# A change to a kernel

A Trainium2 kernel in raw Bass. Each change is traced through the code before it is run; then its result is given, and at the end why.

## The inputs

From the reference program:

~~~python
D_MODEL = 1024
BATCH = 1
SEQ = 256
DEPTH = 1
CHUNK = 64
Q_BLOCK = 128
EPS = 1e-6
DIFF_HEADS = 8
DIFF_DH = 64
DIFF_W = DIFF_HEADS * 2 * DIFF_DH
CH_HEADS = 8
CH_DH = 64
CH_W = CH_HEADS * CH_DH
CH_LEFT = 8
REL_CLIP = 128
PEER_HEADS = 8
PEER_NKEYS = 128
PEER_NEXP = PEER_NKEYS * PEER_NKEYS
PEER_DKEY = 128
PEER_TOPK = 16
PEER_BLOCK = 128
IN_SIZES = (DIFF_W, DIFF_W, DIFF_W, CH_W, CH_W, CH_W, D_MODEL, D_MODEL)
IN_COLS = sum(IN_SIZES)
IN_SPLITS = tuple(int(s) for s in np.cumsum(IN_SIZES)[:-1])
D_MIX = D_MODEL
D_LRU = D_MIX // 2
LRU_BLOCKS = 8
LRU_BLOCK = D_LRU // LRU_BLOCKS
CONV_WIDTH = 4
LRU_C = 8.0
N_HEADS = 8
N_KV_HEADS = 2
GQA_GROUP = N_HEADS // N_KV_HEADS
HEAD_DIM = (D_MIX - D_LRU) // N_HEADS
D_ATTN = N_HEADS * HEAD_DIM
WINDOW = 128
BLOCK_Q = 128
D_FF = 2816
RMS_EPS = 1e-6
D_IN = 2 * D_LRU + (N_HEADS + 2 * N_KV_HEADS) * HEAD_DIM
MASK_VALUE = -1e30
_drawn_inputs = setup_inputs
def setup_inputs(seed=0):
    out = dict(first_inputs(seed))
    for name, value in second_inputs(seed + 1).items():
        if name != "x":
            out[name + "_2"] = value
    return out
def setup_inputs(seed=0):
    import zlib
    import numpy as np
    out = dict(_drawn_inputs(seed))
    spreads = {}
    factors = {'b_gate': 8.0,
     'diff_lk1': 2.829,
     'diff_lq2': 2.92,
     'diff_subln_w': 4.194,
     'chunk_rel_bias': 5.658,
     'norm2_w': 8.0,
     'peer_wq': 2.976,
     'peer_keys': 2.977,
     'peer_u': 3.327,
     'peer_v': 2.956,
     'conv_b_2': 3.366,
     'b_rg_2': 42.749,
     'b_ig_2': 22.072,
     'sinks_2': 2.871,
     'ffn2_post_g_2': 3.737}
    for name, (base, spread) in spreads.items():
        noise = np.random.default_rng([zlib.crc32(name.encode()), seed]).standard_normal(out[name].shape)
        drawn = base * np.exp(spread * noise) if base else spread * noise
        out[name] = __import__('jax').numpy.asarray(drawn.astype(out[name].dtype))
    for name, factor in factors.items():
        out[name] = (out[name] * factor).astype(out[name].dtype)
    return out
~~~

## The kernel

This version passes the check below. Parts that the changes do not touch are left out, as marked.

~~~python
import numpy as np
import concourse.bass as bass
import concourse.mybir as mybir
from contextlib import ExitStack
F32 = mybir.dt.float32
F32R = mybir.dt.float32r
BF16 = mybir.dt.bfloat16
I32 = mybir.dt.int32
U32 = mybir.dt.uint32
ALU = mybir.AluOpType
ACT = mybir.ActivationFunctionType
AX = mybir.AxisListType
P = 128
T = 256
TT = T // P
D = 1024
KD = D // P
EPS = 1e-6
HEADS = 8
SUB = 64
PEER_H, NKEY, TOPK = 8, 128, 16
D_FF = 2816
FT = D_FF // P
LT = 4
CONV = 4
MASKED = -1e30
LAM_INIT = 0.8 - 0.6
CW = 2048
RAW = 2
RING = 4
# ... lines 31 to 34 left out
CH = {}
NCH = 0
for _name, _n in _sizes:
    CH[_name] = NCH
# ... lines 39 to 42 left out
UN = {}
_n0 = 0
for _name, _n in _usizes:
    UN[_name] = _n0
    _n0 += _n
TAILS = ("out", "pv", "dn1", "wo", "dn2")
R_OF = {"out": 0, "pv": 3, "dn1": 8, "wo": 11, "dn2": 14}
HALF = D // 2
# ... lines 51 to 63 left out
def build_program(nc, A, out):
    ctx = ExitStack()
    with ctx:
        def sem(name):
            return ctx.enter_context(nc.semaphore(name))
        def sb(name, shape, dt=F32, at=ctx):
            return at.enter_context(nc.sbuf_tensor(name, shape, dt))
        raw = sb("raw", [P, RAW, CW])
        wh = sb("wh", [P, RING, CW], F32R)
        wl = sb("wl", [P, RING, CW], F32R)
        resid = sb("resid", [P, TT, D])
        sb("shift_x", [P, 48])
        xh = sb("xh", [P, KD, T], F32R)
        xl = sb("xl", [P, KD, T], F32R)
        wb = sb("wb", [P, D])
        wcol = sb("wcol", [P, len(PRE), KD])
        rt = sb("rt", [P, T])
        dg = sb("dg", [P, TT, P])
        ones = sb("ones", [P, P])
        ident = sb("ident", [P, P])
# ... lines 84 to 93 left out
        ssq = sb("ssq", [P, 8])
        var = sb("var", [P, 8])
        nw_i = sb("nw_i", [P, 8], I32)
        nw_a = sb("nw_a", [P, 8])
        nw_b = sb("nw_b", [P, 8])
        rstd = sb("rstd", [P, 8])
# ... lines 100 to 125 left out
        qkT = sb("qkT", [P, 24, T], at=st2)
# ... lines 127 to 174 left out
        y_again = sb("y_again", [P, TT, D], at=st)
        junk_again = sb("junk_again", [P, D], at=st)
# ... lines 177 to 181 left out
        fg = sb("fg", [P, 2, 2, T], at=st1)
# ... lines 183 to 191 left out
        xc = sb("xc", [P, LT, T], at=st1)
        gr = sb("gr", [P, LT, T], at=st1)
        gi = sb("gi", [P, LT, T], at=st1)
        la = sb("la", [P, LT, T], at=st1)
# ... lines 196 to 200 left out
        o2 = sb("o2", [P, TT, 4, P], at=st1)
# ... lines 202 to 210 left out
        hidden = nc.dram_tensor("hidden", (NKEY // 2, P, 2 * T), F32, kind="Internal").ap()
        gates = nc.dram_tensor("gates", (NKEY // 2, P, 2 * T), F32, kind="Internal").ap()
        acc = ctx.enter_context(nc.psum_tensor("acc", [P, 4, 512], F32))
        ub = ctx.enter_context(nc.psum_tensor("ub", [P, 2, 512], F32))
        mb = ctx.enter_context(nc.psum_tensor("mb", [P, 2, 512], F32))
        def turned(k, u):
            bank = (mb[:, 0, :], mb[:, 1, :], ub[:, 1 - u % 2, :], acc[:, 0, :], acc[:, 1, :])
            at = k % 2 * T if k >= 2 else 0
            return bank[k if k < 2 else k // 2 + 1][:, at:at + T]
# ... lines 220 to 226 left out
        w_low = sem("w_low")
        c_done = sem("c_done")
        u_free = sem("u_free")
        c_read = sem("c_read")
        n_ps = sem("n_ps")
# ... lines 232 to 246 left out
        r_ok = sem("r_ok")
# ... lines 248 to 262 left out
        ap_ok = sem("ap_ok")
        old_in = sem("old_in")
# ... lines 265 to 270 left out
        at_d = sem("at_d")
# ... lines 272 to 319 left out
        yl_ok = sem("yl_ok")
        ss_ps = sem("ss_ps")
        ss_sb = sem("ss_sb")
# ... lines 323 to 328 stand in the diff
            stream = A["wstream"]
            for tt in range(TT):
                sp.dma_start(resid[:, tt, :], A["x"][tt * P:tt * P + P, :]).then_inc(x_in[tt], 16)
# ... lines 332 to 334 left out
            def load(c, slot):
                sp.wait_ge(w_low, c - RAW + 1)
                sp.dma_start(raw[:, slot, :],
                             stream[bass.ds(c, 1)].rearrange("a p n -> p (a n)")).then_inc(raw_in[slot], 16)
# ... lines 339 to 344 left out
            for n, (tt, lo, hi) in enumerate(((0, 0, D), (1, 0, HALF), (1, HALF, D))):
                sp.wait_ge(r_ok, R_OF["dn2"] + n + 1)
                sp.dma_start(out[tt * P:tt * P + P, lo:hi], resid[:, tt, lo:hi]).then_inc(x_out, 16)
            sp.wait_ge(x_out, 48)
        @block.gpsimd
        def _(pool):
            def load_wb(n):
# ... lines 352 to 355 left out
                pool.dma_start(wb[:, 0:w], a.to_broadcast([P, w])).then_inc(wb_in, 16)
            pool.dma_start(wcol[:, :, :], A["wcols"]).then_inc(col_in, 16)
            pool.memset(ident[:, :], 0.0).then_inc(pool_c, 1)
# ... lines 359 to 366 left out
            pool.wait_ge(c_done, 2)
# ... lines 368 to 394 left out
            def load(n, k):
                pool.wait_ge(a_l, n - 3)
                pool.sem_inc(pool_go, 1)
                pool.dma_start(hid[:, k, :, :].rearrange("p a b -> p (a b)"),
                               hidden[bass.ds(n, 1)].rearrange("a p n -> p (a n)")).then_inc(fetch[k], 16)
# ... lines 400 to 469 left out
        def _(act):
            def split(c, slot):
# ... lines 472 to 478 left out
            def ahead(c):
                if isinstance(c, int) and c + AHEAD < NCH:
                    split(c + AHEAD, (c + AHEAD) % RING)
            def ahead_at(c, cmod):
                split(c + AHEAD, (cmod + AHEAD) % RING)
# ... lines 484 to 498 left out
            def square(src, scratch, col, scale=1.0):
                if nsq[0]:
                    act.wait_ge(sq_ok, nsq[0])
                act.activation(scratch[:, 0:src.shape[1]], src, ACT.Square, scale=scale,
                               accum_out=ssq[:, col:col + 1]).then_inc(sq_ok, 1)
# ... lines 504 to 550 left out
            def attention(count, n0, sb_, pb_, pt_, mx_, r_, rr_, blocks_of, out_of, beside, sink=False):
                def exps(n):
# ... lines 553 to 555 left out
                    for r in range(2):
                        act.activation(pb_[:, b, r, 0:nk], sb_[:, b, r, 0:nk], ACT.Exp,
                                       bias=mx_[:, b, r:r + 1], scale=-1.0,
                                       accum_out=r_[:, b, r:r + 1]).then_inc(at_ex, 1)
# ... lines 560 to 567 left out
                def output(n):
                    act.wait_ge(at_o, n0 + n + 1)
                    parts, dst = out_of(n)
# ... lines 571 to 574 left out
                    last.then_inc(at_d, 1)
# ... lines 576 to 590 left out
            def gate_bias(g):
                act.wait_ge(u_free, 2 + UN["gate"] + g + 1)
# ... lines 593 to 607 left out
            act.wait_ge(r_ok, R_OF["out"] + 1)
            square(resid_of(0), junk, 0)
            for n in range(2):
                act.wait_ge(r_ok, R_OF["out"] + 2 + n)
                square(resid[:, 1, n * HALF:n * HALF + HALF], junk, 1 + n)
# ... lines 613 to 622 stand in the diff
                for s in range(2):
                    last = act.copy(sc12[:, tt, 4 * k:4 * k + 4, s, :],
                                    acc[:, 2 * k + s, :].rearrange("p (a b) -> p a b", a=4))
                last.then_inc(sk_sb, 1)
            CU, CV = CH["pu"], CH["pv"]
            def hidden_step(n, nmod):
                ahead_at(n + CU, CU + nmod)
                act.wait_ge(c_done, n + (CU + 1))
# ... lines 631 to 634 left out
            for n in range(TOPK_U):
                hidden_step(n, n)
                for tt in range(TT):
# ... lines 638 to 640 left out
                    if n == min(16 * tt + 17, TOPK_U - 1):
# ... lines 642 to 644 left out
                        act.copy(gT[:, 0, tt * P:tt * P + P], mb[:, tt, 2 * P:3 * P]).then_inc(ix_sb, 1)
# ... lines 646 to 662 left out
            def high_step(n, nmod):
                act.wait_ge(hd_m, n + 1)
                if not isinstance(n, int) or n >= 2:
                    act.wait_ge(c_done, n + (CV - 1))
# ... lines 667 to 681 left out
            def ffn(gu, dn, nf, w, stage):
# ... lines 683 to 687 left out
                C, U = CH[gu], UN[gu]
                if stage != "pv":
                    ahead(C - 1)
                normed(w, UN[gu])
                if stage != "pv":
                    square_resid(stage, 0, junk_again)
                square_resid(stage, 1, junk_again)
                if stage == "pv":
# ... lines 696 to 712 stand in the diff
                        act.wait_ge(ls_z, 1)
                        act.activation(lsg[:, 1, :], lsg[:, 0, :], ACT.Exp).then_inc(ls_e, 1)
                    if stage == "pv" and c == CH[dn] + 4:
                        act.wait_ge(ls_z, 2)
                        act.activation(lsg[:, 3, :], lsg[:, 2, :], ACT.Ln).then_inc(ls_e, 1)
                square_acc(dn, junk_again)
# ... lines 719 to 723 left out
            CI, UI, CO = CH["in2"], UN["in2"], CH["wo"]
            def first_tap(t):
                act.wait_ge(u_free, 2 + UI + t // 2 + 1)
# ... lines 727 to 736 left out
            act.wait_ge(c_done, CI + 3)
# ... lines 738 to 769 left out
                    high_out(2)
            attention(8, 24, s2_sb, p2_sb, p2T, smx2, rs2, rr2, lambda n: 2 * (1 + n % 2),
                      lambda n: (2, o2[:, n % 2, n // 2, :]), beside=lru_beside, sink=True)
# ... lines 773 to 793 stand in the diff
            ffn("gu2", "dn2", 22, 4, "wo")
        @block.vector
        def _(v):
            steps = [0]
            def link(ins):
                steps[0] += 1
                ins.then_inc(dve, 1)
                v.wait_ge(dve, steps[0])
            def low(c, slot):
                v.wait_ge(w_high, c + 1)
                v.tensor_tensor(wl[:, slot, :], raw[:, slot % RAW, :], wh[:, slot, :].bitcast(F32),
                                ALU.subtract).then_inc(w_low, 1)
            def ahead(c):
                if c + AHEAD < NCH:
                    low(c + AHEAD, (c + AHEAD) % RING)
            def ahead_at(c, cmod):
                low(c + AHEAD, (cmod + AHEAD) % RING)
# ... lines 811 to 813 left out
            def rsqrt(dst, src, ti, ta, tb):
                guess(dst, src, ti)
                link(v.tensor_tensor(tb, dst, dst, ALU.mult))
                link(v.tensor_tensor(ta, tb, src, ALU.mult))
                link(v.scalar_tensor_tensor(tb, ta, 10.0 / 3.0, ta, ALU.subtract, ALU.mult))
                link(v.scalar_tensor_tensor(dst, tb, 5.0, dst, ALU.add, ALU.mult))
                link(v.tensor_tensor(tb, dst, dst, ALU.mult))
                link(v.tensor_tensor(ta, tb, src, ALU.mult))
                link(v.scalar_tensor_tensor(dst, ta, 64.0 / 3.0, dst, ALU.subtract, ALU.mult))
# ... lines 823 to 828 stand in the diff
                    link(ins)
                guess(rstd[:, w], var[:, w], nw_i[:, w])
                by_square()
                link(v.scalar_tensor_tensor(nw_b[:, w], nw_a[:, w], 10.0 / 3.0, nw_a[:, w], ALU.subtract, ALU.mult))
                link(v.scalar_tensor_tensor(rstd[:, w], nw_b[:, w], 5.0, rstd[:, w], ALU.add, ALU.mult))
# ... lines 834 to 872 left out
                spread_root()
            def scale_row():
                nsc[0] += 1
# ... lines 876 to 882 stand in the diff
                nr[0] += 1
                ins.then_inc(r_ok, 1)
            def half(n):
                return slice(n * HALF, n * HALF + HALF)
            def both_halves():
                link(v.tensor_tensor(ssq[:, 1:2], ssq[:, 1:2], ssq[:, 2:3], ALU.add))
            nol = [0]
            def apply_root(tt):
                v.tensor_scalar(dg[:, tt, :], ident[:, :], rstd[:, tt:tt + 1], None, ALU.mult).then_inc(ap_ok, 1)
            def add_norm_late(scratch, factor=1.0):
# ... lines 893 to 900 left out
                v.tensor_tensor(scratch[:, 1, half(0)], acc[:, 2, :], wb[:, half(0)], ALU.mult)
                squares(1)
                both_halves()
                v.tensor_tensor(scratch[:, 1, half(1)], acc[:, 3, :], wb[:, half(1)], ALU.mult).then_inc(wb_used, 1)
                mean(1, 2, factor=factor)
# ... lines 906 to 915 stand in the diff
                v.wait_ge(r_ok, nr[0])
            def add_norm(stage, scratch, factor=1.0):
                weights()
                squares(1)
                link(v.tensor_tensor(scratch[:, 0, :], acc_of(0), wb[:, :], ALU.mult))
# ... lines 921 to 927 left out
                v.tensor_tensor(scratch[:, 1, half(1)], acc[:, 3, :], wb[:, half(1)], ALU.mult).then_inc(wb_used, 1)
# ... lines 929 to 935 left out
                v.wait_ge(r_ok, nr[0])
            def add_first(stage):
                v.wait_ge(a_half, 2 * TAILS.index(stage) + 1)
                next_resid(v.tensor_tensor(resid[:, 0, :], resid[:, 0, :], acc_of(0), ALU.add))
            def add_half(stage, n):
                if n == 0:
                    v.wait_ge(a_half, 2 * TAILS.index(stage) + 2)
                else:
                    v.wait_ge(c_done, CH[stage] + dict(_sizes)[stage])
# ... lines 945 to 958 left out
            normed(0, UN["qkd"], range(2, KD))
            v.wait_ge(w_high, 1)
            v.tensor_tensor(wl[:, 0, CW // 2:], raw[:, 0, CW // 2:], wh[:, 0, CW // 2:].bitcast(F32),
                            ALU.subtract).then_inc(w_low, 1)
            low(1, 1)
            v.wait_ge(consts, 2)
# ... lines 965 to 978 stand in the diff
            link(v.scalar_tensor_tensor(nd[:, :], ndi[:, :], -1.0, ndi[:, :], ALU.mult, ALU.min))
            link(v.tensor_scalar(nd[:, :], nd[:, :], 8.0, None, ALU.mult))
            v.memset(nd[0:SUB, T - SUB:T], MASKED).then_inc(nd_ok, 1)
            v.wait_ge(par1, 80)
            for k in range(2):
                link(v.tensor_tensor_reduce(lqj[:, :], lq[:, 2 * k, :], lq[:, 2 * k + 1, :], 1.0, 0.0,
# ... lines 985 to 992 stand in the diff
            link(v.tensor_tensor(lams[:, 4:5], lams[:, 3:4], lams[:, 2:3], ALU.subtract))
            link(v.tensor_scalar(lams[:, 5:6], lams[:, 4:5], -LAM_INIT, None, ALU.add))
            v.wait_ge(rb_ok, 1)
            def biased(n, n0, dst, bias_of, mx_, start_of):
# ... lines 997 to 1008 left out
            def first_weights(n):
                b, nk = n % 2, P * (1 + n % 2)
                v.wait_ge(at_ex, 2 * n + 2)
                if n >= 4:
                    v.wait_ge(at_d, n - 3)
                if n < 16:
# ... lines 1015 to 1017 left out
                    v.scalar_tensor_tensor(p_sb[:, b, 0, 0:nk], p_sb[:, b, 1, 0:nk], rc[:, b:b + 1],
                                           p_sb[:, b, 0, 0:nk], ALU.mult, ALU.add).then_inc(at_a, 1)
                else:
                    v.reciprocal(rr[:, n % 4, :], rs[:, b, :]).then_inc(at_a, 1)
            def heads_norm(n):
                if 4 <= n < 20 and n % 2 == 0:
                    h = (n - 4) // 2
                    v.wait_ge(at_d, 2 * h + 2)
                    for tt in range(TT):
                        o = y[:, tt, h * P:h * P + P]
                        ins = v.tensor_tensor_reduce(junk[:, (2 * h + tt) % 8 * P:(2 * h + tt) % 8 * P + P], o, o,
# ... lines 1029 to 1035 left out
                elif n >= 21:
                    for k in {21: range(0, 4), 22: range(4, 12), 23: range(12, 16)}[n]:
                        tt, h = k // 8, k % 8
                        o = y[:, tt, h * P:h * P + P]
                        ins = v.scalar_tensor_tensor(o, o, so[2][:, k:k + 1], subw[:, :], ALU.mult, ALU.mult)
                        if h == 7:
                            ins.then_inc(t_in, 1)
            def beside_out(c):
                v.wait_ge(c_done, CH["qkc"] + c + 1)
                dst = qkT[:, 16 + 2 * c:18 + 2 * c, :] if c < 4 else gate[:, 2 * c - 8:2 * c - 6, :]
                scaled(dst, (UN["qkc"] + c) % 2).then_inc(u_free, 1)
# ... lines 1047 to 1062 left out
            v.wait_ge(at_d, 24)
# ... lines 1064 to 1124 left out
            for tt in range(TT):
                v.wait_ge(sk_sb, 2 * tt + 2)
                units = [(h, s) for h in range(PEER_H) for s in range(2)]
                def each(items, ops):
                    for k, it in enumerate(items):
                        ins = ops(*it)
# ... lines 1131 to 1222 left out
            def weigh(tt):
                v.tensor_tensor(y_again[:, tt, :], resid[:, tt, :], wb[:, :], ALU.mult).then_inc(t_ok, 1)
            def first_norm():
                add_first("pv")
                weights()
                v.wait_ge(r_ok, nr[0])
# ... lines 1229 to 1231 left out
            def two_roots():
                v.wait_ge(r_ok, nr[0])
# ... lines 1234 to 1238 left out
                link(v.tensor_scalar(var[:, 0:2], ssq[:, 0:2], k / D, k * EPS, ALU.mult, ALU.add))
                link(v.scalar_tensor_tensor(var[:, 2:4], var[:, 0:2], EPS, ssq[:, 2:4], ALU.mult, ALU.add))
                root(0, 4)
                spread_root(2)
            def first_scaled():
                for tt in range(TT):
# ... lines 1245 to 1250 stand in the diff
                    v.wait_ge(par1, 80)
                    lamc = cols[:, 7, :]
                    link(v.tensor_scalar(lsg[:, 4, :], lamc, -1.0, None, ALU.mult))
                    v.tensor_tensor(lsg[:, 0, :], lsg[:, 4, :], lamc, ALU.min).then_inc(ls_z, 1)
                elif part == 1:
                    v.wait_ge(ls_e, 1)
                    v.tensor_scalar(lsg[:, 2, :], lsg[:, 1, :], 1.0, None, ALU.add).then_inc(ls_z, 1)
                else:
# ... lines 1259 to 1268 left out
                    link(v.tensor_tensor(lsg[:, 3, :], lsg[:, 3, :], lsg[:, 4, :], ALU.add))
                    link(v.tensor_scalar(lsg[:, 3, :], lsg[:, 3, :], -8.0, None, ALU.mult))
            def ffn(gu, dn, nf, w, stage):
                if stage == "pv":
# ... lines 1273 to 1295 stand in the diff
                        v.wait_ge(f_l, n - 1)
                    v.tensor_tensor(ff[:, b, :], fs[:, b, :], fg[:, b, 1, :], ALU.mult
                                    ).then_inc(f_f, 1)
                    v.wait_ge(f_f, n + 1)
                    v.tensor_copy(fh[:, dst, :], ff[:, b:b + 1, :]).then_inc(f_h, 1)
# ... lines 1301 to 1314 stand in the diff
                        softplus((c - CH[dn]) // 2)
                if dn == "dn1":
                    add_norm_late(y_again, factor=0.5)
                else:
                    add_norm(dn, y_again, factor=0.5)
# ... lines 1320 to 1324 left out
            CI, UI, CO = CH["in2"], UN["in2"], CH["wo"]
            def convolve(t):
                v.wait_ge(tap_ok, t + 1)
                for w in range(1, CONV):
                    ins = v.scalar_tensor_tensor(xc[:, t, :], xin[:, t, w:w + T], cols[:, w, t:t + 1],
# ... lines 1330 to 1332 left out
                ins.then_inc(xc_ok, 1)
            def take(u):
                b = (UI + u) % 2
                v.wait_ge(c_done, CI + u + 1)
                if u < 2:
                    ins = scaled(xin[:, 2 * u:2 * u + 2, CONV - 1:], b)
                elif u == 2:
                    ins = v.tensor_tensor(q2T[:, 4, :], ub[:, b, 0:T], rt[:, :], ALU.mult)
                elif u < 5:
                    ins = scaled(q2T[:, 2 * u - 6:2 * u - 4, :], b)
                else:
                    ins = scaled(gl[:, 2 * u - 10:2 * u - 8, :], b)
                ins.then_inc(u_free, 1)
# ... lines 1346 to 1367 left out
            def win_weights(n):
                v.wait_ge(at_ex, 2 * (24 + n) + 2)
                if n >= 4:
                    v.wait_ge(at_d, 24 + n - 3)
                v.reciprocal(rr2[:, n % 4, :], rs2[:, n % 2, :]).then_inc(at_a, 1)
            def low_out(k):
                v.wait_ge(ot_high, k + 1)
                v.scalar_tensor_tensor(ol[:, k, :], acc[:, k, 0:T], cols[:, 9, k:k + 1], oh[:, k, :].bitcast(F32),
                                       ALU.mult, ALU.subtract).then_inc(ot_low, 1)
# ... lines 1377 to 1400 left out
            for n in range(8):
                if n + 2 < 8:
                    win_bias(n + 2)
                if n + 1 < 8:
                    win_weights(n + 1)
# ... lines 1406 to 1420 stand in the diff
            v.wait_ge(gl_ok, 1)
            v.tensor_tensor(hs[:, :, :], hs[:, :, :], gl[:, :, :], ALU.mult).then_inc(yq_ok, 1)
            v.wait_ge(yq_ok, 1)
            for t in range(LT):
                v.wait_ge(yh_ok, t + 1)
                v.scalar_tensor_tensor(xl[:, t, :], hs[:, t, :], cols[:, 8, t:t + 1], xh[:, t, :].bitcast(F32),
# ... lines 1427 to 1432 stand in the diff
            v.wait_ge(ss_sb, 1)
            root(4, 8)
            link(v.tensor_tensor(rstd[:, 4:6], rstd[:, 4:6], rstd[:, 6:8], ALU.mult))
            v.scalar_tensor_tensor(rstd[:, 4:6], rstd[:, 4:6], 1.0 / k2, var[:, 6:8], ALU.mult, ALU.mult
# ... lines 1437 to 1443 stand in the diff
                    rows = y_again[:, tt, lo:hi]
                    ins = v.tensor_tensor(rows, bank, rows, ALU.add)
                    ins.then_inc(yt_ok, 1)
                def constant(tt):
                    link(v.scalar_tensor_tensor(var[:, tt:tt + 1], ssq[:, tt:tt + 1], k2 / D, ssq[:, 6 + tt:7 + tt],
                                                ALU.mult, ALU.add))
                    root(tt, tt + 1)
                weights()
# ... lines 1452 to 1462 stand in the diff
                    else:
                        v.wait_ge(c_done, CO + 4)
                    both(1, n * HALF, n * HALF + HALF, 3 + n)
                    v.wait_ge(yt_ok, 2 + n)
                    ins = v.tensor_tensor(y2_late[:, half(n)], y_again[:, 1, half(n)], wb[:, half(n)], ALU.mult)
                ins.then_inc(wb_used, 1)
                squares(2)
                both_halves()
                constant(1)
# ... lines 1472 to 1478 stand in the diff
        def _(pe):
            pe.sem_inc(u_free, 2)
            pe.wait_ge(consts, 2)
# ... lines 1482 to 1485 left out
            def turn_half(src, u, tt, n):
                for k in range(4 * n, 4 * n + 4):
                    last = pe.transpose(turned(k, u)[:, tt * P:tt * P + P],
                                        src[:, tt, k * P:k * P + P], ident[:, :])
                    if tt == TT - 1:
                        last.then_inc(n_ps, 1)
# ... lines 1492 to 1500 left out
            nap = [0]
            def turn_scaled(src, u):
                for tt in range(TT):
                    nap[0] += 1
                    pe.wait_ge(ap_ok, nap[0])
                    for k in range(KD):
                        last = pe.matmul(turned(k, u)[:, tt * P:tt * P + P], src[:, tt, k * P:k * P + P],
                                         dg[:, tt, :], start=True, stop=True)
# ... lines 1509 to 1532 stand in the diff
                pe.wait_ge(dg_ok, nsc[0])
                pe.matmul(mb[:, 0, 0:T], ones[:, :], dg[:, :, :].rearrange("p a b -> p (a b)"),
                          start=True, stop=True).then_inc(sc_ps, 1)
            nin = [0]
            def transpose(src, tiles, bank=acc):
# ... lines 1538 to 1549 left out
            def three(dst, stand, move, first, last):
                (sh, sl), (mh, ml) = stand, move
                pe.matmul(dst, sh, mh, start=first, stop=False)
                pe.matmul(dst, sh, ml, start=False, stop=False)
                return pe.matmul(dst, sl, mh, start=False, stop=last)
            def unit_tile(slot, ubank, t, kt=KD, at=0, sh=xh, sl=xl, fresh=False, pieces=False, ks=None):
                for k in ks or range(kt):
                    if fresh and t == 0:
                        pe.wait_ge(n_low, nn[0] - KD + k + 1)
# ... lines 1559 to 1565 left out
            def unit(slot, u, ubank, kt=KD, at=0, sh=xh, sl=xl, tiles=2, fresh=False, pieces=False):
                if u is not None:
                    pe.wait_ge(u_free, u + 1)
# ... lines 1569 to 1571 left out
            def unit_chunk(c, cmod, u, umod, tiles=2, fresh=False):
                pe.wait_ge(w_low, c + 1)
                unit(cmod % RING, u, umod % 2, tiles=tiles, fresh=fresh).then_inc(c_done, 1)
            def split_unit(c, u):
                pe.wait_ge(w_low, c + 1)
                pe.wait_ge(u_free, u + 1)
# ... lines 1578 to 1583 stand in the diff
                for k in range(4 // width):
                    for tt in range(TT):
                        for nb in range(width):
                            o = (k * width + nb) * 512
                            tok = slice(tt * P, tt * P + P)
                            ins = three(bank[:, tt * width + nb, :],
# ... lines 1590 to 1592 left out
                ins.then_inc(c_done, 1)
            def acc_tail(c, cmod, halves, beside=None, fresh=False):
                many = len(halves)
                def part(tt, nb):
                    tok = slice(tt * P, tt * P + P)
                    for j, (sh, sl) in enumerate(halves):
                        if (tt, nb) == (0, 0):
                            pe.wait_ge(w_low, c + j + 1)
                        slot = (cmod + j) % RING
                        for k in range(2):
                            o = (2 * k + nb) * 512
                            ins = three(acc[:, 2 * tt + nb, :], (sh[:, k, tok], sl[:, k, tok]),
# ... lines 1605 to 1612 left out
                part(1, 1).then_inc(c_done, many)
            turn_normed(resid, UN["qkd"], [(x_in[0], 16), (x_in[1], 16), (x_in[1], 16)])
            pe.wait_ge(first_low, 1)
            pe.wait_ge(u_free, 1)
# ... lines 1617 to 1624 stand in the diff
            for k in range(2):
                acc_chunk(CH["vc"] + k, CH["vc"] + k, xh, xl, 4 * k, k == 0, k == 1, width=1, bank=mb)
            def attention(count, n0, q_of, k_of, pb_, pt_, v_of, single_of, opening, beside, front=None):
                def scores(n):
# ... lines 1629 to 1632 left out
                    for r in range(2):
                        rows = slice(SUB * r, SUB * r + SUB)
# ... lines 1635 to 1647 left out
                def output(n):
                    b = n % 2
                    pe.wait_ge(at_v, n0 + n + 1)
                    if n >= 1:
                        pe.wait_ge(at_d, n0 + n)
# ... lines 1653 to 1674 left out
            def gates_beside(n):
                c, u = CH["qkc"] + n // 2, UN["qkc"] + n // 2
                if n % 2 == 0:
                    pe.wait_ge(w_low, c + 1)
                    pe.wait_ge(u_free, u + 1)
                last = unit_tile(c % RING, u % 2, n % 2)
                if n % 2 == 1:
                    last.then_inc(c_done, 1)
# ... lines 1683 to 1688 left out
            for u in range(4):
                pe.wait_ge(w_low, CH["bd"] + u + 1)
                n = UN["bd"] + u
                unit((CH["bd"] + u) % RING, n, n % 2, sh=odh, sl=odl, pieces=u == 0).then_inc(c_done, 1)
# ... lines 1693 to 1695 left out
            for c in range(CH["bc"], CH["bc"] + 2):
                pe.wait_ge(w_low, c + 1)
# ... lines 1698 to 1709 left out
            pe.wait_ge(u_free, 2 + UN["wq"] + 4)
            pe.wait_ge(keys_in, 16)
            for n in range(4):
# ... lines 1713 to 1715 left out
                for s in range(2):
                    rows = slice(SUB * s, SUB * s + SUB)
# ... lines 1718 to 1733 left out
            def spread(n, b):
# ... lines 1735 to 1737 left out
                for k in range(GT):
                    dst = acc[:, 2 * b + k // 4, k % 4 * NKEY:(k % 4 + 1) * NKEY]
# ... lines 1740 to 1773 left out
            acc_tail(CV + 63, CV + 63, [(ah[:, 1, :, :], al[:, 1, :, :])],
                     beside=lambda: turn_resid("pv", UN["gu1"], tts=(0,)))
            def ffn(gu, dn, nf, stage):
# ... lines 1777 to 1787 stand in the diff
                    pe.wait_ge(f_l, nf + 2 * k + 2)
                    acc_chunk(CH[dn] + k, CH[dn] + k, fh, fl, 2 * k, k == 0, False)
                pe.wait_ge(f_l, nf + FT)
                acc_tail(CH[dn] + 9, CH[dn] + 9, [(fh[:, k:k + 2], fl[:, k:k + 2]) for k in (18, 20)])
            ffn("gu1", "dn1", 0, "pv")
# ... lines 1793 to 1795 left out
            CI, UI, CO = CH["in2"], UN["in2"], CH["wo"]
            pe.wait_ge(w_low, CI + 3)
# ... lines 1798 to 1805 left out
            last.then_inc(c_done, 1)
# ... lines 1807 to 1813 left out
            pe.wait_ge(w_low, CI + 5)
            pe.wait_ge(u_free, UI + 5)
            unit_tile((CI + 4) % RING, (UI + 4) % 2, 0)
            pe.wait_ge(u_free, 2 + UI + 4)
            pe.wait_ge(rg_sb, LT)
            pe.wait_ge(v2_sb, 1)
            def last_heads():
                unit_tile((CI + 4) % RING, (UI + 4) % 2, 1).then_inc(c_done, 1)
            def gate_piece(n, ks):
                c, u = CI + 5 + n // 4, UI + 5 + n // 4
                if n % 4 == 0:
                    pe.wait_ge(w_low, c + 1)
                    pe.wait_ge(u_free, u + 1)
                return unit_tile(c % RING, u % 2, n // 2 % 2, ks=ks)
            def gate_beside(n):
                if n < 7:
                    last = gate_piece(n, range(4 * (n % 2), 4 * (n % 2) + 4))
                    if n == 3:
                        last.then_inc(c_done, 1)
# ... lines 1833 to 1838 left out
            def front(n):
                if n == 2:
                    pe.wait_ge(u_free, 2 + UI + 5)
                if n == 6:
                    pe.wait_ge(at_b, 24 + 7)
                    pe.wait_ge(at_d, 24 + 4)
                    turn_out(0)
                    turn_out(1)
                if n == 7:
                    pe.wait_ge(at_b, 24 + 8)
                    pe.wait_ge(at_d, 24 + 6)
# ... lines 1850 to 1853 left out
            gate_piece(7, range(6, 8)).then_inc(c_done, 1)
            for j in range(2):
                pe.wait_ge(w_low, CO + j + 1)
                for tt, nb in ((1, 0), (0, 0), (0, 1), (1, 1)):
                    if (j, tt, nb) == (0, 0, 0):
                        pe.wait_ge(u_free, 2 + UI + 7)
                    for k in range(2):
# ... lines 1861 to 1864 left out
                        ins = three((ub, mb)[tt][:, nb, :], (oh[:, 2 * j + k, tok], ol[:, 2 * j + k, tok]),
# ... lines 1866 to 1881 left out
def layout(inputs):
# ... lines 1883 to 1907 left out
    for name, b in (("1", "ffn1"), ("2", "ffn2")):
        gu = tiles(n[f"{b}_w_gu_2"][0]).reshape(2, FT, P, D).transpose(1, 2, 0, 3).reshape(FT, P, CW)
# ... lines 1910 to 1917 left out
    wo = n["w_o_2"][0]
# ... lines 1919 to 1954 left out
~~~

## The check

Each version is built for the chip and then run in the instruction-level simulator with its race detector on. The run must end, and the outputs must be finite and agree with the reference within bounds. A version can fail by a data race, a semaphore race, a deadlock, NaN or inf, wrong values, a read of memory that it has not written, or a refusal by the build. The simulator fills memory that was never written with NaN and refuses most reads of bytes that still belong to an earlier tile.

## Change 1, to the kernel above

~~~diff
--- before.py
+++ after.py
@@ -323,6 +323,7 @@
         rel_ok = sem("rel_ok")
         b_ok = sem("b_ok")
         yt_ok = sem("yt_ok")
+        oq_ok = sem("oq_ok")
         block = ctx.enter_context(nc.Block())
         @block.sync
         def _(sp):
@@ -613,10 +614,10 @@
             normed(1, UN["wq"])
             ahead(CH["out"] + 3)
             for u in range(4):
-                ahead(CH["wq"] + u)
                 act.wait_ge(c_done, CH["wq"] + u + 1)
                 act.copy(pqT[:, 2 * u:2 * u + 2, :],
                          ub[:, (UN["wq"] + u) % 2, :].rearrange("p (a b) -> p a b", a=2)).then_inc(u_free, 1)
+                ahead(CH["wq"] + u)
             for n in range(4):
                 tt, k = n // 2, n % 2
                 act.wait_ge(sk_ps, n + 1)
@@ -696,17 +697,21 @@
                     ahead(C - 1)
                     act.wait_ge(t_ok, 2)
                     square(y_again[:, 1, :], junk_again, 3, ROOT / 32.0)
-                def hidden(c, cmod, u, umod, n, b):
-                    ahead_at(c, cmod)
+                def silu(u, n, b):
                     if not isinstance(n, int) or n >= 2:
                         act.wait_ge(f_f, n - 1)
                     act.wait_ge(u_free, u + 3)
                     act.activation(fs[:, b, :], fg[:, b, 0, :], ACT.Silu).then_inc(f_s, 1)
-                for j in range(2):
-                    hidden(C + j, C + j, U + j, U + j, nf + j, j % 2)
-                with act.Fori(0, 5) as i:
+                ahead(C)
+                ahead(C + 1)
+                for j in range(6):
+                    silu(U + j, nf + j, j % 2)
+                    if j >= 1 and j < 5:
+                        ahead(C + j + 1)
+                with act.Fori(1, 5) as i:
                     for j in range(2, 6):
-                        hidden(i * 4 + (C + j), C + j, i * 4 + (U + j), U + j, i * 4 + (nf + j), j % 2)
+                        ahead_at(i * 4 + (C + j), C + j)
+                        silu(i * 4 + (U + j), i * 4 + (nf + j), j % 2)
                 for c in range(CH[dn], CH[dn] + 10):
                     ahead(c)
                     if stage == "pv" and c == CH[dn] + 2:
@@ -773,21 +778,28 @@
             act.wait_ge(m2_ok, 1)
             act.activation(th[:, :, :], th[:, :, :], ACT.Sqrt, scale=-1.0).then_inc(mu_ok, 1)
             high_out(3)
+            ahead(CO)
             act.wait_ge(u_free, 2 + UI + 7)
             act.activation(gl[:, :, :], gl[:, :, :], ACT.Gelu_apprx_tanh).then_inc(gl_ok, 1)
-            ahead(CO)
+            o2f = o2[:, :, :, :].rearrange("p a b c -> p a (b c)")
+            for tt in range(TT):
+                if tt:
+                    act.wait_ge(oq_ok, tt)
+                act.activation(junk_again[:, 0:HALF], o2f[:, tt, :], ACT.Square,
+                               accum_out=ssq[:, 4 + tt:5 + tt]).then_inc(oq_ok, 1)
             act.wait_ge(yq_ok, 1)
             for t in range(LT):
                 act.activation(xh[:, t, :], hs[:, t, :], ACT.Copy, scale=cols[:, 8, t:t + 1]).then_inc(yh_ok, 1)
             act.activation(gr[:, :, :], hs[:, :, :], ACT.Square).then_inc(yq_ok, 1)
+            ahead(CO + 1)
             act.wait_ge(c_done, CO + 2)
             act.wait_ge(rel_ok, 1)
             for tt in range(TT):
                 for nb in range(2):
                     act.activation(y_again[:, tt, nb * HALF:nb * HALF + HALF], (ub, mb)[tt][:, nb, :], ACT.Copy,
                                    scale=rstd[:, 4 + tt:5 + tt]).then_inc(b_ok, 1)
-            ahead(CO + 1)
             ahead(CO + 2)
+            act.wait_ge(oq_ok, TT)
             for n, (tt, lo, hi) in enumerate(((0, 0, D), (1, 0, HALF), (1, HALF, D))):
                 act.wait_ge(yt_ok, n + 1)
                 square(y_again[:, tt, lo:hi], junk_again, n)
@@ -823,6 +835,10 @@
             def root(lo, hi):
                 w = slice(lo, hi)
                 def by_square():
+                    if hi - lo > 2:
+                        link(v.tensor_tensor(nw_b[:, w], rstd[:, w], rstd[:, w], ALU.mult))
+                        link(v.tensor_tensor(nw_a[:, w], nw_b[:, w], var[:, w], ALU.mult))
+                        return
                     for t in range(lo, hi):
                         x, z = var[:, t:t + 1], rstd[:, t:t + 1]
                         ins = v.scalar_tensor_tensor(nw_a[:, t:t + 1], z, x, z, ALU.mult, ALU.mult)
@@ -876,7 +892,8 @@
                 v.wait_ge(sc_ps, nsc[0])
                 link(v.tensor_copy(rt[:, :], mb[:, 0, 0:T]))
             def scaled(dst, bank):
-                return v.tensor_tensor(dst, ub[:, bank, :].rearrange("p (a b) -> p a b", a=2),
+                src = ub[:, bank, :] if bank is not None else mb[:, 1, :]
+                return v.tensor_tensor(dst, src.rearrange("p (a b) -> p a b", a=2),
                                        rt[:, None, :].to_broadcast([P, 2, T]), ALU.mult)
             nr = [0]
             def next_resid(ins):
@@ -906,10 +923,15 @@
                 root(1, 2)
                 v.wait_ge(wb_used, nwb[0])
                 apply_root(1)
-            def normed_late(w, u, rows):
+            def normed_late(w, u, rows, first=None, split=None):
                 normed(w, u)
+                if split is not None:
+                    ahead(split)
                 nol[0] += 1
                 v.wait_ge(old_in, nol[0])
+                if first is not None:
+                    next_resid(v.scalar_tensor_tensor(resid[:, 0, :], first, rstd[:, 0:1], resid[:, 0, :],
+                                                      ALU.mult, ALU.add))
                 for n in range(2):
                     next_resid(v.scalar_tensor_tensor(resid[:, 1, half(n)], rows[:, half(n)], rstd[:, 1:2],
                                                       resid[:, 1, half(n)], ALU.mult, ALU.add))
@@ -965,14 +987,16 @@
             diagonal()
             def project(i, j):
                 v.wait_ge(c_done, i * 4 + (j + 1))
-                scaled(qkT[:, bass.ds(i * 8 + 2 * j, 2), :], j % 2).then_inc(u_free, 1)
-            scale_row()
-            project(0, 0)
+                scaled(qkT[:, bass.ds(i * 8 + 2 * j, 2), :], j % 2 if (i, j) != (0, 2) else None).then_inc(u_free, 1)
             low(AHEAD - 1, AHEAD - 1)
             ahead(0)
-            for j in range(1, 4):
-                ahead(j)
+            scale_row()
+            for j in range(3):
                 project(0, j)
+            ahead(1)
+            project(0, 3)
+            ahead(2)
+            ahead(3)
             v.wait_ge(par1, 80)
             v.tensor_tensor(wcol[:, 2, :], wcol[:, 2, :], fcol[:, :], ALU.mult)
             v.wait_ge(consts, 4)
@@ -985,8 +1009,8 @@
                                             ALU.mult, ALU.add, lams[:, k:k + 1]))
             v.engine_nop().then_inc(lam_s, 2)
             for j in range(4):
+                project(1, j)
                 ahead(4 + j)
-                project(1, j)
             for c in range(CH["vd"], CH["qkc"]):
                 ahead(c)
             v.wait_ge(lam_e, 1)
@@ -1245,6 +1269,7 @@
                     next_resid(v.tensor_scalar(resid[:, tt, :], y_again[:, tt, :], rstd[:, tt:tt + 1], None,
                                                ALU.mult))
                 v.wait_ge(r_ok, nr[0])
+            y2_first = xc[:, :, :].rearrange("p a b -> p (a b)")
             y2_late = la[:, :, :].rearrange("p a b -> p (a b)")
             def softplus(part):
                 if part == 0:
@@ -1273,23 +1298,17 @@
                     first_norm()
                     normed(w, UN[gu])
                 else:
-                    normed_late(w, UN[gu], y2_late)
+                    normed_late(w, UN[gu], y2_late, first=y2_first, split=CH["wo"] + 2)
                 if stage == "pv":
                     two_roots()
                 else:
                     ahead(CH[gu] - 1)
                     diagonal()
                 C, U = CH[gu], UN[gu]
-                def hidden(c, cmod, u, umod, n, b, dst):
-                    first = isinstance(n, int) and n == nf
-                    if first:
-                        scale_row()
-                    else:
-                        ahead_at(c, cmod)
+                def take(c, bank, b):
                     v.wait_ge(c_done, c + 1)
-                    scaled(fg[:, b, :, :], umod % 2).then_inc(u_free, 1)
-                    if first:
-                        ahead_at(c, cmod)
+                    scaled(fg[:, b, :, :], bank).then_inc(u_free, 1)
+                def finish(u, n, b, dst):
                     v.wait_ge(u_free, u + 3)
                     v.wait_ge(f_s, n + 1)
                     if not isinstance(n, int) or n >= 2:
@@ -1301,14 +1320,32 @@
                     v.wait_ge(f_h, n + 1)
                     v.tensor_tensor(fl[:, dst, :], ff[:, b:b + 1, :], fh[:, dst, :].bitcast(F32),
                                     ALU.subtract).then_inc(f_l, 1)
-                for j in range(2):
-                    hidden(C + j, C + j, U + j, U + j, nf + j, j % 2, slice(j, j + 1))
-                    if j == 0 and stage == "pv":
-                        first_scaled()
-                with v.Fori(0, 5) as i:
+                def finish_first(j):
+                    finish(U + j, nf + j, j % 2, slice(j, j + 1))
+                ahead(C)
+                scale_row()
+                take(C, U % 2, 0)
+                take(C + 1, (U + 1) % 2, 1)
+                finish_first(0)
+                finish_first(1)
+                take(C + 2, None, 0)
+                ahead(C + 1)
+                finish_first(2)
+                take(C + 3, (U + 3) % 2, 1)
+                ahead(C + 2)
+                finish_first(3)
+                for j in range(4, 6):
+                    take(C + j, (U + j) % 2, j % 2)
+                    ahead(C + j - 1)
+                    finish_first(j)
+                if stage == "pv":
+                    first_scaled()
+                ahead(C + 5)
+                with v.Fori(1, 5) as i:
                     for j in range(2, 6):
-                        hidden(i * 4 + (C + j), C + j, i * 4 + (U + j), U + j, i * 4 + (nf + j), j % 2,
-                               bass.ds(i * 4 + j, 1))
+                        ahead_at(i * 4 + (C + j), C + j)
+                        take(i * 4 + (C + j), (U + j) % 2, j % 2)
+                        finish(i * 4 + (U + j), i * 4 + (nf + j), j % 2, bass.ds(i * 4 + j, 1))
                 for c in range(CH[dn], CH[dn] + 10):
                     ahead(c)
                     if stage == "pv" and c - CH[dn] in (1, 3, 5):
@@ -1406,15 +1443,9 @@
                 lru_beside(n)
             take(6)
             low_out(2)
-            v.wait_ge(at_d, 32)
-            o2f = o2[:, :, :, :].rearrange("p a b c -> p a (b c)")
-            for tt in range(TT):
-                ins = v.tensor_tensor_reduce(y_again[:, tt, 0:HALF], o2f[:, tt, :], o2f[:, tt, :], 1.0, 0.0,
-                                             ALU.mult, ALU.add, ssq[:, 4 + tt:5 + tt])
-            link(ins)
-            low_out(3)
             v.wait_ge(mu_ok, 1)
             link(v.tensor_tensor(gi[:, :, :], gi[:, :, :], th[:, :, :], ALU.mult))
+            low_out(3)
             for t in range(LT):
                 ins = v.tensor_tensor_scan(hs[:, t, :], la[:, t, :], gi[:, t, :], 0.0, ALU.mult, ALU.add)
             link(ins)
@@ -1427,6 +1458,7 @@
                                        ALU.mult, ALU.subtract).then_inc(yl_ok, 1)
             ahead(CO)
             k2 = ROOT ** 2
+            v.wait_ge(oq_ok, TT)
             link(v.tensor_scalar(var[:, 4:6], ssq[:, 4:6], k2 / 512, k2 * EPS, ALU.mult, ALU.add))
             v.wait_ge(ss_ps, 1)
             v.tensor_scalar(var[:, 6:8], acc[:, 3, 0:2], k2 / 512, k2 * EPS, ALU.mult, ALU.add).then_inc(ss_sb, 1)
@@ -1437,7 +1469,6 @@
                                    ).then_inc(rel_ok, 1)
             link(v.tensor_scalar(ssq[:, 6:8], var[:, 6:8], EPS, None, ALU.mult))
             def mixer_norm():
-                z0 = xc[:, :, :].rearrange("p a b -> p (a b)")
                 def both(tt, lo, hi, parts):
                     v.wait_ge(b_ok, parts)
                     bank = acc_of(0) if tt == 0 else acc[:, 2 + lo // HALF, :]
@@ -1452,11 +1483,10 @@
                 v.wait_ge(a_half, 2 * TAILS.index("wo") + 1)
                 both(0, 0, D, 2)
                 v.wait_ge(yt_ok, 1)
-                link(v.tensor_tensor(z0, y_again[:, 0, :], wb[:, :], ALU.mult))
+                link(v.tensor_tensor(y2_first, y_again[:, 0, :], wb[:, :], ALU.mult))
                 squares(1)
                 constant(0)
-                next_resid(v.scalar_tensor_tensor(resid[:, 0, :], z0, rstd[:, 0:1], resid[:, 0, :],
-                                                  ALU.mult, ALU.add))
+                apply_root(0)
                 for n in range(2):
                     if n == 0:
                         v.wait_ge(a_half, 2 * TAILS.index("wo") + 2)
@@ -1472,7 +1502,6 @@
                 v.wait_ge(wb_used, nwb[0])
                 apply_root(1)
             ahead(CO + 1)
-            ahead(CO + 2)
             mixer_norm()
             ffn("gu2", "dn2", 22, 4, "wo")
         @block.tensor
@@ -1509,24 +1538,33 @@
                         if tt == TT - 1:
                             last.then_inc(n_ps, 1)
                 nn[0] += KD
-            def turn_added(stage, u, rows):
-                pe.wait_ge(r_ok, R_OF[stage] + 1)
-                for n in range(2):
-                    turn_half(resid, u, 0, n)
-                def old(k):
-                    return pe.matmul(turned(k, u)[:, P:T], resid[:, 1, k * P:k * P + P], ident[:, :],
+            def turn_added(stage, u, rows, first=None):
+                def old(k, tt):
+                    return pe.matmul(turned(k, u)[:, tt * P:tt * P + P], resid[:, tt, k * P:k * P + P], ident[:, :],
                                      start=True, stop=False)
-                for k in (0, 1, 2, 4, 6):
-                    old(k)
-                nap[0] += 1
-                pe.wait_ge(ap_ok, nap[0])
-                for k in range(KD):
-                    if k in (3, 5, 7):
-                        last = old(k)
-                        if k == 7:
-                            last.then_inc(old_in, 1)
-                    pe.matmul(turned(k, u)[:, P:T], rows[:, k * P:k * P + P], dg[:, 1, :],
-                              start=False, stop=True).then_inc(n_ps, 1)
+                def added(tt, new):
+                    for k in (0, 1, 2, 4, 6):
+                        old(k, tt)
+                    nap[0] += 1
+                    pe.wait_ge(ap_ok, nap[0])
+                    for k in range(KD):
+                        if k in (3, 5, 7):
+                            ins = old(k, tt)
+                            if k == 7 and tt == TT - 1:
+                                ins.then_inc(old_in, 1)
+                        ins = pe.matmul(turned(k, u)[:, tt * P:tt * P + P], new[:, k * P:k * P + P], dg[:, tt, :],
+                                        start=False, stop=True)
+                        if tt == TT - 1:
+                            ins.then_inc(n_ps, 1)
+                if first is None:
+                    pe.wait_ge(r_ok, R_OF[stage] + 1)
+                    for n in range(2):
+                        turn_half(resid, u, 0, n)
+                else:
+                    pe.wait_ge(b_ok, 4)
+                    pe.wait_ge(yt_ok, 1)
+                    added(0, first)
+                added(1, rows)
                 nn[0] += KD
             def scale_row():
                 nsc[0] += 1
@@ -1578,6 +1616,17 @@
                 unit_tile(c % RING, u % 2, 0)
                 scale_row()
                 unit_tile(c % RING, u % 2, 1).then_inc(c_done, 1)
+            def third_unit(c):
+                pe.wait_ge(w_low, c + 1)
+                for t in range(2):
+                    for k in range(KD):
+                        o = (t * KD + k) * P
+                        last = three(mb[:, 1, t * T:t * T + T],
+                                     (wh[:, c % RING, o:o + P], wl[:, c % RING, o:o + P]),
+                                     (xh[:, k, :], xl[:, k, :]), k == 0, k == KD - 1)
+                    if t == 0:
+                        scale_row()
+                last.then_inc(c_done, 1)
             def acc_chunk(c, cmod, sh, sl, k0, first, last, width=2, bank=acc):
                 pe.wait_ge(w_low, c + 1)
                 slot = cmod % RING
@@ -1617,8 +1666,9 @@
             unit_tile(0, 0, 0, fresh=True)
             pe.wait_ge(w_low, 1)
             unit_tile(0, 0, 1).then_inc(c_done, 1)
-            scale_row()
-            for j in range(1, 8):
+            unit_chunk(1, 1, 1, 1)
+            third_unit(2)
+            for j in range(3, 8):
                 unit_chunk(j, j, j, j)
             for k in range(4):
                 acc_chunk(CH["vd"] + k, CH["vd"] + k, xh, xl, 2 * k, k == 0, k == 3)
@@ -1777,11 +1827,17 @@
                 if stage == "pv":
                     turn_resid(stage, UN[gu], tts=(1,))
                 else:
-                    turn_added(stage, UN[gu], la[:, :, :].rearrange("p a b -> p (a b)"))
+                    turn_added(stage, UN[gu], la[:, :, :].rearrange("p a b -> p (a b)"),
+                               first=xc[:, :, :].rearrange("p a b -> p (a b)"))
                 C, U = CH[gu], UN[gu]
                 unit_chunk(C, C, U, U, fresh=True)
-                split_unit(C + 1, U + 1)
-                with pe.Fori(0, 5) as i:
+                unit_chunk(C + 1, C + 1, U + 1, U + 1)
+                third_unit(C + 2)
+                unit_chunk(C + 3, C + 3, U + 3, U + 3)
+                pe.wait_ge(u_free, U + 4)
+                unit_chunk(C + 4, C + 4, None, U + 4)
+                unit_chunk(C + 5, C + 5, U + 5, U + 5)
+                with pe.Fori(1, 5) as i:
                     for j in range(2, 6):
                         unit_chunk(i * 4 + (C + j), C + j, i * 4 + (U + j), U + j)
                 for k in range(9):
~~~

### Trace

1. The hunks in order.
 - Semaphore `oq_ok` is added.
 - ACT wq loop: the split moves after the copy.
 - ACT ffn: `hidden` becomes `silu`, six units are peeled, and the loop is `Fori(1, 5)`.
 - ACT mixer: o2 squares on ACT write `junk_again` and `ssq` columns 4 and 5; `ahead(CO)` and `ahead(CO + 1)` come earlier.
 - DVE: wide `by_square`; `scaled` may read `mb[:, 1, :]`; `normed_late` gains `first` and `split`.
 - DVE projections are reordered, and unit 2 is read from mb bank 1.
 - DVE ffn: `take`/`finish`, later `first_scaled`, `y2_first` in `xc`, later row-0 residual, o2 squares and `at_d` wait removed, `apply_root(0)`.
 - PE: `turn_added` takes both rows, and `third_unit` writes mb bank 1 and contains `scale_row`.

2. wq on ACT. Does the later split starve PE? `ahead(CH["out"] + 3)` precedes the loop, and copy u=0 waits only for the first wq chunk. The value of `AHEAD` and the DVE side are left out. With `AHEAD` 3 (RING 4, and `low(AHEAD - 1, ...)` following `low(1, 1)`), chunks wq to wq+2 are already split, and wq+3 is split after copy 0. No printed line makes chunk wq depend on that split.

3. First projections. PE: chunk 0 in ub0; chunk 1 in ub1 with `u_free >= 2` (starts at 2); chunk 2 in mb1, no `u_free` wait. Is mb1 free? It held turned block k=1, and `unit_tile(0, 0, 0, fresh=True)` waits `n_low` for every k, so its readers are finished. `scale_row` writes mb0, another bank, so DVE's `rt` copy cannot collide with tile 1 in mb1.
 DVE now does `low(2)` and `low(3)` before `scale_row`, and PE needs `w_low >= 3` for chunk 2. Load 3 needs `w_low >= 2`, so this advances. Projections 0, 1, 2 wait `c_done` 1, 2, 3 and bring `u_free` to 3, 4, 5. Unit 3 waits 4, which frees ub1; unit 4 waits 5. The next mb1 writer is vc, behind unit 7's `u_free >= 8`, past projection 2.
 Chunk 4 needs `low(4)` from `ahead(1)`, issued before `project(0, 3)`. Chunk 7 needs `low(7)`, issued after `project(1, 0)`. Neither is a cycle.

4. `third_unit` addressing. It uses `(t * KD + k) * P`, at most 15*128, ending at 2048 = CW. The passing code's separate subtract of `wl[:, 0, CW // 2:]` for tile 1 agrees with a tile-major layout. Each half has its own start flag. The second start clears bits of the bank, not data, and tile 0's group is already finished.

5. The ffn banks. PE unit C+3 waits U+4, reached after takes C and C+1, so its ub bank is free. C+4 waits U+4 explicitly and uses unit C's bank. C+5 waits U+6, after takes through C+3. At loop i=1, j=2, C+6 waits U+7, after take C+4. The last trip i=4, j=5 gives C+21: 6 + 16 = 22 units, which is FT.
 `fg[:, 0]` is rewritten by take C+2 only after `finish_first(0)`, which waits `f_s >= n + 1`; thus Silu has read it. DVE's own `fg` read is covered by `f_f`. Buffer 1 behaves likewise.

6. The ffn weight ring, as a deadlock question. ACT splits C+3 and C+4, then Silu 0, Silu 1, split C+5, Silu 2, split C+6, Silu 3, C+7, Silu 4, C+8, Silu 5. DVE lows: C+3; takes 0, 1; finishes 0, 1; take 2; C+4; finish 2; take 3; C+5; finish 3; take 4; C+6; finish 4; take 5; C+7; finish 5; C+8.
 Split C+4 needs raw load C+4, which waits `w_low >= C + 3`, met by chunk C+2's low, and needs PE's unit C finished. Split C+6 needs low C+4, issued before finish 2. Split C+8 needs low C+6, issued before finish 4. `scale_row` on DVE waits for PE tile 0 of chunk C+2, whose low precedes it. In the loop, low C+9 needs split C+9 and chunk C+5, both reachable. No cycle appears.

7. `first_scaled` after unit 5. It reads `y_again` and `rstd[:, 0:2]` from `two_roots`. Nothing printed in the peeled units writes either, and the same two `r_ok` increments remain before `dn1`.

8. Wide `by_square`: `nw_b = rstd²`, `nw_a = nw_b·var`, each linked. The following step overwrites `nw_b` from `nw_a`, so the scratch is dead. The polynomial input is unchanged apart from rounding order.

9. o2 squares on ACT. Who orders ACT's o2 writes before the reads, with `v.wait_ge(at_d, 32)` gone? The Trainium skill's VectorE page warns that same-engine order alone leaves stale reads, with a ScalarE case. `high_out(3)` precedes them; it consumes PE's transposes of the last head pair. The `at_d` wait before that transpose is in left-out lines; heads 0 to 2 show `24 + 4` and `24 + 6`. ACT also passes `u_free >= 2 + UI + 7` in between.
 The second square waits `oq_ok` 1, so `junk_again` is ordered; later squares wait `oq_ok` 2. DVE waits `oq_ok` 2 before `ssq[:, 4:6]`. `y_again` loses only a scratch write. Moving `mu_ok` before `low_out(3)` is safe, since ACT's Sqrt precedes `high_out(3)`.

10. `turn_added` for wo. The old `r_ok` 12 wait is replaced by `b_ok >= 4` and `yt_ok >= 1`. Banks: mb0, mb1 and one ub bank were read by ACT's four copies, covered by `b_ok` 4; acc0 and acc1 by `both(0, ...)`, covered by `yt_ok` 1. DVE's later reads touch acc2 and acc3 only.
 Is the old residual complete? DVE waited `r_ok` at the end of the earlier `normed_late`, before producing `yt_ok` 1. Row 0's new operand `xc` is linked before `apply_root(0)` raises `ap_ok`. The dg rows were last read by a scale row DVE has waited for, and `diagonal()` follows `normed`, past the last `n_ps`.
 Accumulation: k = 2, 4, 6 finish before `old(3)`, `old(5)`, `old(7)` start in the same bank. The PSUM page says a start flag clears bits only, so row 0's data is not lost; no partial sum is lost either, since those groups are finished.

11. Late residual row 0. DVE writes `resid[:, 0]` after `old_in`, raised by row 1's `old(7)`. MATMULs complete in program order on the TensorE page, so row 0's reads are done. `rstd[:, 0:1]` survives, because `constant(1)` works on column 1. ACT's `square_resid` waits `r_ok` 12, which DVE reaches after `normed`, and ACT's own `normed` comes first.
 `low(CO + 5)` moved there: its split follows the b_ok copies. Load CO+6 needs only low CO+4, already made by `ahead(CO + 1)`. PE's fresh unit needs that same low.

12. Weighing: no certain fault was found. The riskiest new access is ACT reading o2, closed by `high_out(3)` through PE's transpose; the riskiest bank is mb1, closed by the `n_low` waits of the fresh unit. Left-out split, `normed` and `turn_out` lines hold the remaining risk, a race or a deadlock. The forecast is a pass.

Verdict before the run: it passes the check (chance of passing: 83 in 100).

### Result

The version passed the check. It also gave the right result on a Trainium2 chip.

## Why change 1 passed

A near version failed with a data race:

~~~text
PsumBankConflict: PSUM bank conflict (core 0): PE WRITE(mb) and the earlier Activation READ(mb) both use PSUM bank 6, partitions 0-31, and nothing orders them: the earlier instruction is Activation instruction #676 and engine PE is only synchronized with Activation instructions through #675.
Prior Instruction I-1810 : ACT Activation out=[dt.float32@y_again_set+1024:[[2048, 128], [1, 512]]] in=[dt.float32@mb_set:[[1024, 128], [1, 512]], 0, dt.float32@rstd_set+5:[[8, 128], [1, 1]], 0] func=ActivationFunctionType.Copy  update:S[b_ok]++1
[cut]
~~~

From that version to this one:

~~~diff
--- before.py
+++ after.py
@@ -1562,4 +1562,5 @@
                         turn_half(resid, u, 0, n)
                 else:
+                    pe.wait_ge(b_ok, 4)
                     pe.wait_ge(yt_ok, 1)
                     added(0, first)
~~~

The easiest place to break was the first write of `added(0, first)`. `old(0, 0)` is a matmul into `turned(0, u)`, which is `mb[:, 0, :]`. By allocation `acc` takes banks 0 to 3, `ub` 4 and 5, and `mb` 6 and 7, so this is the message's bank 6.

ACT's four copies read `(ub, mb)[tt][:, nb, :]`, each raising `b_ok`. `yt_ok` 1 follows `both(0, 0, D, 2)`, which waits for only two of them, the `ub` reads. The near version had that wait alone. Its message names the third copy: output `y_again_set+1024`, scale `rstd_set+5`, so tt = 1, nb = 0. PE was synchronized only through the instruction before it. `pe.wait_ge(b_ok, 4)` covers both `mb` reads.

Before the change, PE waited `r_ok` 12, raised after `squares(1)`. That likely waits for ACT's square of row 0, which ACT issues after all four copies. `apply_root(0)` now follows `squares(1)`, but the first `old` calls run before the `ap_ok` wait.

The message gives the rule: two engines on one bank and partitions must be ordered. The PSUM page adds that the hardware does not arbitrate and colliding reads mostly return wrong data. This version also gave the right result on the chip; the near version on a chip is not run.

The trace in hindsight. Step 10 decided it: it assigned the `mb` reads to `b_ok` 4 and the `acc` reads to `yt_ok` 1, and the near version's message confirms that `yt_ok` 1 alone does not cover the `mb` reads. Step 12 ranked o2 and the `n_low` waits for mb1 as riskiest, while the demonstrated danger was mb bank 0 at this wait.



Steps 2, 3, 6 and 11 took `AHEAD` as 3, inferred because its value is left out. Step 9 rested on left-out `at_d` waits and on the unseen body of `high_out`. The result settles these for the checker: no race on o2 and no deadlock in the ring. The chip run gave the right result.

To carry over. When a matmul into a reused PSUM bank moves ahead of the wait that used to order it, list every earlier reader of that bank and count how many semaphore increments each remaining wait implies; here `yt_ok` 1 implied two copies, and four were needed.
